# A change to a kernel

A Trainium2 kernel in Tile. Each change is traced through the code before it is run; then its result is given, and at the end why.

## The inputs

From the reference program:

~~~python
D_MODEL = 1024
BATCH = 1
SEQ = 256
DEPTH = 1
N_HEADS = 8
HEAD_DIM = 64
ATTN_WIDTH = N_HEADS * HEAD_DIM
MOBA_BLOCK = 256
MOBA_TOPK = 3
MOBA_Q_CHUNK = 64
POOL_WINDOWS = (2, 4, 8, 16)
POOL_GROUPS = len(POOL_WINDOWS)
POOL_WIDTH = D_MODEL // 2
POOL_GROUP_WIDTH = POOL_WIDTH // POOL_GROUPS
N_BRANCHES = 2
IN_WIDTH = 3 * ATTN_WIDTH + POOL_WIDTH + N_BRANCHES * D_MODEL
REL_BUCKETS = 32
REL_MAX_DIST = 128
N_EXPERT_GROUPS = 4
EXPERTS_PER_GROUP = 8
N_EXPERTS = N_EXPERT_GROUPS * EXPERTS_PER_GROUP
EXPERT_TOPK = 2
D_EXPERT = D_MODEL // 2
N_MOD = 6
EPS = 1e-6
NEG_INF = -1e30
V_DIM = 2 * HEAD_DIM
QK_WIDTH = N_HEADS * 2 * HEAD_DIM
ATTN_WIDTH_2 = N_HEADS * V_DIM
Q_BLOCK = 128
SUBLN_EPS = 1e-5
LRU_WIDTH = D_MODEL
LRU_BLOCKS = 16
LRU_BLOCK_W = LRU_WIDTH // LRU_BLOCKS
CONV_WIDTH = 4
LRU_C = 8.0
N_GROUPS = 4
N_EXPERTS_2 = N_GROUPS * EXPERTS_PER_GROUP
TOP_K_INNER = 2
EXPERT_FF = 512
ROUTER_BIAS_SCALE = 0.01
PLE_DIM = 256
NORM_EPS = 1e-6
def setup_inputs(seed=0):
    out = dict(first_inputs(seed))
    for name, value in second_inputs(seed + 1).items():
        if name != "x":
            out[name + "_2"] = value
    return out
def setup_inputs(seed=0):
    import zlib
    import numpy as np
    out = dict(_drawn_inputs(seed))
    spreads = {}
    factors = {'norm1_g': 3.501,
     'b_gate': 8.0,
     'b_router_group': 64.0,
     'b_router_expert': 11.591,
     'lam_q1_2': 14.945,
     'b_rg_2': 29.054,
     'b_ig_2': 8.0,
     'b_rt_group_2': 20.513,
     'b_rt_expert_2': 4.297,
     'g_ple_2': 6.898}
    for name, (base, spread) in spreads.items():
        noise = np.random.default_rng([zlib.crc32(name.encode()), seed]).standard_normal(out[name].shape)
        drawn = base * np.exp(spread * noise) if base else spread * noise
        out[name] = jnp.asarray(drawn.astype(out[name].dtype))
    for name, factor in factors.items():
        out[name] = (out[name] * factor).astype(out[name].dtype)
    return out
~~~

## The kernel

This version passes the check below. Parts that the changes do not touch are left out, as marked.

~~~python
import math
from contextlib import ExitStack
from itertools import islice
import numpy as np
import concourse.bass as bass
import concourse.tile as tile
from concourse import mybir
from concourse._compat import with_exitstack
F32 = mybir.dt.float32
F32R = mybir.dt.float32r
BF16 = mybir.dt.bfloat16
I32 = mybir.dt.int32
U32 = mybir.dt.uint32
AF = mybir.ActivationFunctionType
OP = mybir.AluOpType
X = mybir.AxisListType.X
PSUM = bass.MemoryType.PSUM
DRAM = bass.MemoryType.DRAM
P = 128
D = 1024
KC = D // P
T = 256
PIECE = 1024
PPC = 2
HALF = PIECE // 2
AHEAD = 4
CH = PIECE * PPC
NB8 = 20
NS = 3
NR = 36
E = 32
CAP = 64
XB = 4
NEG = -1e30
EPS = 1e-6
VEC = {}
def _vec_layout():
    o = 0
    for name, n in (("c", 8), ("b_ada", 48), ("norm1_g", 8), ("b_gate", 16), ("pool_scale", 4),
                    ("norm2_g", 8), ("norm_f_g", 8), ("g_mix", 8), ("b_conv", 8), ("w_conv", 32),
                    ("b_rg", 8), ("b_ig", 8), ("lru_lambda", 8), ("g_moe", 8), ("g_ple", 8),
                    ("g_final", 8), ("g_subln", 1), ("lam", 4)):
        VEC[name] = (o, n)
        o += n
    return o
NVEC = _vec_layout()
class Stream:
    def __init__(self, nc, pool, src, depth):
        self.nc, self.pool, self.src, self.depth = nc, pool, src, depth
        self.n = src.shape[0]
        self.tiles = {}
        self.next = 0
        self.pos = 0
    def floor(self, piece):
        c = piece // PPC
        while self.next < min(self.n, c + self.depth):
            t = self.pool.tile([P, CH], F32, tag="s8", name=f"ring{self.next}")
            self.nc.sync.dma_start(t, self.src[self.next])
            self.tiles[self.next] = t
            self.next += 1
    def at(self, piece, n=1):
        c, o = divmod(piece, PPC)
        assert o + n <= PPC
        return self.tiles[c][:, o * PIECE:(o + n) * PIECE]
    def take(self, n=1):
        i = self.pos
        self.pos += n
        return i
@with_exitstack
def two_blocks(ctx: ExitStack, tc: tile.TileContext, a, dbg=None):
    nc = tc.nc
    dbg = dbg or {}
    stop = dbg.get("stop")
    const = ctx.enter_context(tc.tile_pool(name="const", bufs=1))
    s8 = ctx.enter_context(tc.tile_pool(name="s8", bufs=NB8))
    q4 = ctx.enter_context(tc.tile_pool(name="q4", bufs=2))
    t2 = ctx.enter_context(tc.tile_pool(name="t2", bufs=7))
    t1 = ctx.enter_context(tc.tile_pool(name="t1", bufs=8))
    tiny = ctx.enter_context(tc.tile_pool(name="tiny", bufs=2))
    psy = ctx.enter_context(tc.tile_pool(name="psy", bufs=4, space=PSUM))
    pss = ctx.enter_context(tc.tile_pool(name="pss", bufs=4, space=PSUM))
    dram = ctx.enter_context(tc.tile_pool(name="dram", bufs=1, space=DRAM))
    ctx.enter_context(tc.manual_schedule())
    count = [0]
    def new(pool, shape, tag, dt=F32):
        count[0] += 1
        return pool.tile(shape, dt, tag=tag, name=f"{tag}_{count[0]}")
    def big(dt=F32):
        return new(s8, [P, KC, T], "s8", dt)
    def ybank():
        return new(psy, [P, 2, T], "y")
    def sbank(shape=(P, 512)):
        return new(pss, list(shape), "s")
# ... lines 94 to 97 left out
    def dump(name, src):
        if name in dbg:
            nc.gpsimd.dma_start(dbg[name], src)
    st = Stream(nc, s8, a["w_all"], NB8 - 8 - NS)
    vec = const.tile([P, NVEC], F32, name="vec")
    nc.sync.dma_start(vec, a["vec"])
    xT = big()
    nc.scalar.dma_start(xT, a["xT"])
    relb = const.tile([E, 8], F32, name="relb")
# ... lines 107 to 111 left out
    rbias = const.tile([P, 2, 36], F32, name="rbias")
    for i, n in enumerate(("rb1", "rb2")):
        src = a[n]
        nc.scalar.dma_start(rbias[:, i], bass.AP(tensor=src.tensor, offset=src.offset, ap=[[0, P], [1, 36]]))
    st.floor(0)
    def v(name, i=0, n=1):
        o = VEC[name][0]
        return vec[:, o + i:o + i + n]
    ident = const.tile([P, P], F32, name="ident")
    pool.memset(ident, 0.0)
    pool.affine_select(ident, ident, pattern=[[1, P]], compare_op=OP.not_equal, fill=1.0, base=0,
                       channel_multiplier=-1)
    flip = new(t1, [P, P], "t1")
    pool.memset(flip, 0.0)
    pool.affine_select(flip, flip, pattern=[[1, P]], compare_op=OP.not_equal, fill=1.0, base=1 - P,
                       channel_multiplier=1)
    mean = const.tile([P, KC, 2], F32, name="mean")
# ... lines 129 to 131 left out
    ones = const.tile([P, P], F32, name="ones")
    dve.memset(ones, 1.0)
    eps = const.tile([P, 2], F32, name="eps")
    dve.memset(eps[:, 0:1], EPS)
    dve.memset(eps[:, 1:2], 1e-5)
    before = const.tile([P, P], BF16, name="before")
    ones_b = const.tile([P, P], BF16, name="ones_b")
    dve.memset(ones_b, 1.0)
    pool.memset(before, 1.0)
    pool.affine_select(before, before, pattern=[[1, P]], compare_op=OP.is_gt, fill=0.0, base=0,
                       channel_multiplier=-1)
    causal = const.tile([P, T], F32, name="causal")
# ... lines 144 to 146 left out
    early = const.tile([P, 16], F32, name="early")
    pool.iota(early, pattern=[[1, 16]], base=1, channel_multiplier=0, allow_small_or_imprecise_dtypes=True)
    dve.reciprocal(early, early)
    islot = const.tile([P, XB, CAP], F32, name="islot")
    pool.iota(islot, pattern=[[T, XB], [1, CAP]], base=0, channel_multiplier=0,
              allow_small_or_imprecise_dtypes=True)
    slot = const.tile([P, T // CAP, E], F32, name="slot")
    for hh in range(2):
        pool.iota(slot[hh * CAP:(hh + 1) * CAP], pattern=[[CAP, T // CAP], [T, E]], base=0,
                  channel_multiplier=1, allow_small_or_imprecise_dtypes=True)
    erow = const.tile([P, E], F32, name="erow")
    pool.iota(erow, pattern=[[1, E]], base=0, channel_multiplier=0, allow_small_or_imprecise_dtypes=True)
    trow = const.tile([1, 2, E], BF16, name="trow")
    for i in range(2):
        dve.tensor_scalar(trow[:, i], erow[0:1], float(T), None, op0=OP.mult)
    down = const.tile([P, 4], F32, name="down")
    pool.iota(down, pattern=[[-1, 4]], base=4, channel_multiplier=0, allow_small_or_imprecise_dtypes=True)
    pow2 = const.tile([1, E], F32, name="pow2")
# ... lines 165 to 167 left out
    mod = const.tile([P, 48], F32, name="mod")
    warm = const.tile([P, 1], F32, name="warm")
    def table(func):
        act(warm, eps[:, 0:1], func)
    class Mean:
        def __init__(self, n=1):
            self.n = n
            self.ps = sbank([n, T])
        def add(self, sq, k):
            mm(self.ps, mean[:, k, 0:self.n], sq, start=(k == 0), stop=(k == KC - 1))
        def by_token(self):
            row = new(t1, [self.n, T], "t1")
            dve.tensor_copy(row, self.ps)
            tp = sbank([P, 2, self.n])
            for t in range(2):
                nc.tensor.transpose(tp[:, t], row[:, t * P:(t + 1) * P], ident[0:self.n, 0:self.n])
            return tp
    def square(src):
        sq = new(t1, [P, T], "t1")
        act(sq, src, AF.Square)
        return sq
    def rsqrt(src, e=0):
        r = new(tiny, [P, 2, 1], "rs")
        act(r, src, AF.Sqrt, bias=eps[:, e:e + 1])
        dve.reciprocal(r, r)
        return r
    def row_of(col):
        ps = sbank([P, T])
        for t in range(2):
            nc.tensor.transpose(ps[:, t * P:(t + 1) * P], col[:, t].to_broadcast([P, P]), ident)
        return ps
    def normed(h, cols, row, shift=None):
        ts = []
        def scaled(k):
            t = new(t1, [P, T], "t1")
            dve.scalar_tensor_tensor(t, xT[:, k], cols[:, k:k + 1], row, op0=OP.mult, op1=OP.mult)
            ts.append(t)
        scaled(0)
        for k in range(KC):
# ... lines 207 to 212 left out
            else:
                nc.scalar.copy(h[0][:, k], ts[k])
                (pool if k % 2 else dve).tensor_tensor(h[1][:, k], ts[k], h[0][:, k].bitcast(F32),
                                                       op=OP.subtract)
    def halves(h, l, src, scale=None):
        if scale is None:
            nc.scalar.copy(h, src)
            dve.tensor_tensor(l, src, h.bitcast(F32), op=OP.subtract)
        else:
            act(h, src, AF.Copy, scale=scale)
            dve.scalar_tensor_tensor(l, src, scale, h.bitcast(F32), op0=OP.mult, op1=OP.subtract)
    cut = {}
    def split(i, half):
        src = st.at(i)[:, half * HALF:(half + 1) * HALF]
        if half == 0:
            cut[i] = new(s8, [P, 2, 2, HALF], "s8", F32R)
        wh, wl = cut[i][:, half, 0], cut[i][:, half, 1]
        nc.scalar.copy(wh, src)
        dve.tensor_tensor(wl, src, wh.bitcast(F32), op=OP.subtract)
        return wh, wl
    def three(out, w, x, first, last):
        (wh, wl), (xh, xl) = w, x
        mm(out, wh, xh, start=first, stop=False, skip_group_check=True)
        mm(out, wh, xl, start=False, stop=False, skip_group_check=True)
        mm(out, wl, xh, start=False, stop=last, skip_group_check=True)
    back = []
    def tick():
        for g in list(back):
            if next(g, back) is back:
                back.remove(g)
    def drain():
        while back:
            tick()
    class Job:
        def __init__(self, n, prod, post=None, halved=True):
            self.i = st.take(n)
            self.n, self.prod, self.post, self.halved = n, prod, post, halved
    class Halves:
        def __init__(self, job, ready, ahead):
            self.job, self.ready, self.ahead = job, ready, ahead
        def __call__(self, half):
            self.ahead(self.job, half)
            return self.ready.pop((self.job, half))
    def run(jobs):
# ... lines 257 to 260 left out
        def ahead(job, half):
            n = where[job, half] + AHEAD if job else AHEAD
            while made[0] < min(n, len(units)):
                u = units[made[0]]
                ready[u] = split(u[0].i, u[1])
                made[0] += 1
        st.floor(jobs[0].i)
        ahead(None, 0)
        for n, j in enumerate(jobs):
            st.floor(j.i)
            j.prod(Halves(j, ready, ahead) if j.halved else st.at(j.i, j.n))
            if j.post:
                j.post()
            tick()
    def features(w, x, nk=KC, out=None, m=0):
        out = ybank()[:, 0] if out is None else out
        per = HALF // P
        for k in range(nk):
            half, o = divmod(m * nk + k, per)
            if o == 0 or k == 0 and m == 0:
                w.now = w(half)
            wh, wl = (t[:, o * P:(o + 1) * P] for t in w.now)
            three(out, (wh, wl), (x[0][:, k], x[1][:, k]), k == 0, k == nk - 1)
        return out
    def tokens(w, x, out, k0, width, first):
        per = HALF // width
        for half in range(2):
            wh, wl = w(half)
            for i in range(per):
                k = k0 + half * per + i
                c = slice(i * width, (i + 1) * width)
                for t in range(2):
                    s = slice(t * P, (t + 1) * P)
                    mm(out[t], x[0][:, k, s], wh[:, c], start=first(k, t), stop=False, skip_group_check=True)
                    mm(out[t], x[0][:, k, s], wl[:, c], start=False, stop=False, skip_group_check=True)
                    mm(out[t], x[1][:, k, s], wh[:, c], start=False, stop=(k == KC - 1), skip_group_check=True)
    def stats_later(m_acc, sq, k):
        def gen():
            yield
            m_acc.add(sq, k)
        back.append(gen())
    class Tokens:
        def __init__(self, wr):
            self.wr = wr
            self.tp = [[sbank() for q in range(2)] for t in range(2)]
            self.zq = new(psy, [P, 2, NR], "y")
            self.ss = new(tiny, [P, 2, 5], "ssq")
            self.rest = new(tiny, [P, 2], "rest")
        def chunk(self, k):
            q, i = divmod(k, 4)
            for t in range(2):
                nc.tensor.transpose(self.tp[t][q][:, i * P:(i + 1) * P], xT[:, k, t * P:(t + 1) * P], ident)
            for t in range(2):
                mm(self.zq[:, t], xT[:, k, t * P:(t + 1) * P], self.wr[:, k], start=(k == 0 and t == 0),
                   stop=(k == KC - 1), skip_group_check=True)
            if k % 2 or k == KC - 2:
                part = k // 2 if k < KC - 1 else 4
                c = slice((i - 1 if k % 2 and k < KC - 1 else i) * P, (i + 1) * P)
                for t in range(2):
                    junk = new(t1, [P, T], "t1")
                    act(junk[:, 0:c.stop - c.start], self.tp[t][q][:, c], AF.Square,
                        accum_out=self.ss[:, t, part:part + 1])
            if k == KC - 2:
                dve.tensor_reduce(self.rest, self.ss[:, :, 0:4], axis=X, op=OP.add)
                dve.tensor_scalar(self.rest, self.rest, 1.0 / D, EPS, op0=OP.mult, op1=OP.add)
        def later(self, k):
            def gen():
                yield
                self.chunk(k)
            back.append(gen())
        def root(self):
            r = new(tiny, [P, 2, 1], "rs")
            for t in range(2):
                act(r[:, t], self.ss[:, t, 4:5], AF.Sqrt, bias=self.rest[:, t:t + 1], scale=1.0 / D)
            dve.reciprocal(r, r)
            return r
    def moe(tok, gain, shift, rb, depth, late_jobs, hooks):
        def small(n, name):
            return new(tiny, [P, 2, n], name)
        def bc(x, n):
            return x.to_broadcast([P, 2, n])
        r = tok.root()
        cp = new(psy, [P, 3, E], "y")
        mm(cp[:, 0:2], ones_b[0:1, :], trow, start=True, stop=False, skip_group_check=True)
        z = new(t1, [P, 2, NR], "t1")
        for t in range(2):
            dve.scalar_tensor_tensor(z[:, t], tok.zq[:, t], r[:, t], rb, op0=OP.mult, op1=OP.add)
        h2h, h2l = (new(s8, [P, 2, D], "s8", F32R) for _ in range(2))
        turns = []
        for q in range(2):
            for t in range(2):
                s = slice(q * 512, (q + 1) * 512)
                act(h2h[:, t, s], tok.tp[t][q], AF.Copy, scale=r[:, t])
                turns.append((h2l[:, t, s], tok.tp[t][q], r[:, t], h2h[:, t, s].bitcast(F32)))
        table(AF.Exp)
        def low():
            out, tp, s, hi = turns.pop(0)
            dve.scalar_tensor_tensor(out, tp, s, hi, op0=OP.mult, op1=OP.subtract)
        zg = z[:, :, 0:4]
        gm = small(1, "gm")
        dve.tensor_reduce(gm, zg, axis=X, op=OP.max)
        go = small(4, "go")
        dve.tensor_tensor(go, zg, bc(gm, 4), op=OP.is_equal)
        dve.tensor_tensor(go, go, down[:, None, :].to_broadcast([P, 2, 4]), op=OP.mult)
        gf = small(1, "gf")
        dve.tensor_reduce(gf, go, axis=X, op=OP.max)
        dve.tensor_tensor(go, go, bc(gf, 4), op=OP.is_equal)
        dve.tensor_scalar(go, go, -NEG, NEG, op0=OP.mult, op1=OP.add)
        zm = new(t1, [P, 2, E], "t1")
        dve.tensor_tensor(zm.rearrange("p t (g e) -> p t g e", g=4),
                          z[:, :, 4:36].rearrange("p t (g e) -> p t g e", g=4),
                          go[:, :, :, None].to_broadcast([P, 2, 4, 8]), op=OP.add)
        m8 = small(8, "m8")
        i8 = new(tiny, [P, 2, 8], "i8", U32)
        for t in range(2):
            dve.max(m8[:, t], zm[:, t])
        for t in range(2):
            dve.max_index(i8[:, t], m8[:, t], zm[:, t])
        choice = new(tiny, [P, 2, 2, 1], "choice")
        dve.tensor_copy(choice.rearrange("p k t o -> p t (k o)"), i8[:, :, 0:2])
        oh = new(t1, [P, 2, 2, E], "t1")
        dve.tensor_tensor(oh, erow[:, None, None, :].to_broadcast([P, 2, 2, E]),
                          choice.to_broadcast([P, 2, 2, E]), op=OP.is_equal)
        both = new(t1, [P, 2, E], "t1", BF16)
        dve.tensor_tensor(both, oh[:, 0], oh[:, 1], op=OP.add)
        for i, w, t in ((0, before, 0), (1, before, 1), (1, ones_b, 0), (2, ones_b, 0), (2, ones_b, 1)):
            mm(cp[:, i], w, both[:, t], start=False, stop=True, skip_group_check=True)
        low()
        dve.tensor_tensor(oh, oh, cp[:, None, 0:2, :].to_broadcast([P, 2, 2, E]), op=OP.mult)
        keys = new(tiny, [P, 2, 2, 1], "keys")
        dve.tensor_reduce(keys, oh, axis=X, op=OP.add)
        def onehots(n, ncap, base, to=None):
            kb = keys
            if base:
                kb = to["kb"] if to else new(tiny, [P, 2, 2, 1], "kb")
                dve.tensor_scalar(kb, keys, float(-base), None, op0=OP.add)
            g = to["g"] if to else new(t2, [P, 2, n * ncap], "t2", F32R)
            for t in range(2):
                eq = to["eq"][:, :, 0:n * ncap] if to else new(t2, [P, 2, n * ncap], "t2")
                eq = eq.rearrange("p k (a b) -> p k a b", a=n)
                dve.tensor_tensor(eq, islot[:, None, :n, :ncap].to_broadcast([P, 2, n, ncap]),
                                  kb[:, :, t, :, None].to_broadcast([P, 2, n, ncap]), op=OP.is_equal)
                dve.tensor_tensor(g[:, t].rearrange("p (a b) -> p a b", a=n), eq[:, 0], eq[:, 1], op=OP.add)
            return g
        def gather(g, xg, ks, n, ps=None):
            ps = sbank() if ps is None else ps
            ps = ps[:, 0:len(ks) * n].rearrange("p (k n) -> p k n", n=n)
            for i, k in enumerate(ks):
                for t in range(2):
                    for h in (h2h, h2l):
                        mm(ps[:, i], h[:, t, k * P:(k + 1) * P], g[:, t], start=(t == 0 and h is h2h),
                           stop=(t == 1 and h is h2l), skip_group_check=True)
            for i, k in enumerate(ks):
                b = shift[:, k:k + 1] if shift is not None else None
                if k % 2 == 0:
                    act(xg[:, k], ps[:, i], AF.Copy if b is None else AF.Identity, scale=gain[:, k:k + 1],
                        **({} if b is None else {"bias": b}))
                elif b is None:
                    dve.tensor_scalar(xg[:, k], ps[:, i], gain[:, k:k + 1], None, op0=OP.mult)
                else:
                    dve.tensor_scalar(xg[:, k], ps[:, i], gain[:, k:k + 1], b, op0=OP.mult, op1=OP.add)
        def gate_up(xg, s, gu, k, between=None):
            ps = k["gu"]
            for c in range(KC):
                if c == 5 and between:
                    between()
                w = gu(c)
                for j in range(2):
                    mm(ps[j * CAP:(j + 1) * CAP], xg[:, c, s], w[:, j * 512:(j + 1) * 512],
                       start=(c == 0), stop=(c == KC - 1), skip_group_check=True)
        def silu(k):
            ps = k["gu"]
            act(k["sg"], ps[:, 0:T], AF.Silu)
            dve.tensor_tensor(k["ac"], k["sg"], ps[:, T:], op=OP.mult)
        def turn(k):
            for i in range(2):
                nc.tensor.transpose(k["tp"][:, i * P:(i + 1) * P], k["ac"][:, i * P:(i + 1) * P], ident)
            nc.scalar.copy(k["at"][:, 0], k["tp"][:, 0:P])
            dve.tensor_copy(k["at"][:, 1], k["tp"][:, P:2 * P])
        def selector(e, b, k):
            sc = slot[:, b, e:e + 1]
            eq = k["eq"]
            dve.tensor_scalar(eq, keyrow, sc, None, op0=OP.is_equal)
            dve.tensor_tensor(k["pk"], eq[:, 0], eq[:, 1], op=OP.add)
            dve.scalar_tensor_tensor(eq, keyrow, sc, wrow, op0=OP.is_equal, op1=OP.mult, accum_out=k["ws"])
        def project(dn, k):
            ps = k["dn"]
            for i in range(2):
                for j in range(2):
                    w = dn(2 * j + i)
                    for m in range(2):
                        mm(ps[m * CAP:(m + 1) * CAP], k["at"][:, i, j * CAP:(j + 1) * CAP],
                           w[:, m * 512:(m + 1) * 512], start=(i == 0 and j == 0), stop=(i == 1 and j == 1),
                           skip_group_check=True)
            halves(k["yh"], k["yl"], ps, k["ws"])
        def combine(k, first):
            for i in range(4):
                for half in ("yh", "yl"):
                    for m in range(2):
                        c = 4 * m + i
                        s = slice(m * CAP, (m + 1) * CAP)
                        mm(y[c // 2][:, c % 2], k[half][s, i * P:(i + 1) * P], k["pk"][s],
                           start=(first and half == "yh" and c % 2 == 0), stop=False, skip_group_check=True)
        ov = new(q4, [P, 2, 512], "q4", F32R)
        xa = new(q4, [P, 1024], "q4")
        extra = {"xg": xa[:, 0:512].rearrange("p (k c) -> p k c", k=KC), "yh": ov[:, 0], "yl": ov[:, 1]}
        ats = [x.rearrange("p (i n) -> p i n", i=2) for x in (xa[:, 512:768], xa[:, 768:1024], new(t1, [P, T], "t1"))]
        extra["g"] = new(t1, [P, 2, CAP], "t1", F32R)
        extra["pk"] = new(t1, [P, T], "t1", F32R)
        extra["ws"] = new(tiny, [P, 1], "wsx")
        extra["kb"] = new(tiny, [P, 2, 2, 1], "kbx")
        first = []
        for e in range(E):
            if e in late_jobs:
                late_jobs[e] = late_jobs[e]()
            first.append(st.take(12))
        xgs = {}
        def batch(b):
            xgs[b] = (big(), onehots(XB, CAP, b * XB * T))
        def part(b, q):
            xg, g = xgs[b]
            gather(g, xg, [2 * q, 2 * q + 1], XB * CAP)
        batch(0)
        while turns:
            low()
        for q in range(4):
            part(0, q)
        keyrow, wrow = new(t2, [P, 2, T], "t2"), new(t2, [P, 2, T], "t2")
        def rows(src, r, copy):
            rp = sbank([P, 2, T])
            for j in range(2):
                for t in range(2):
                    nc.tensor.transpose(rp[:, j, t * P:(t + 1) * P], src[:, j, t].to_broadcast([P, P]), ident)
            copy(r, rp)
        over = new(tiny, [1, 4], "over", I32)
        for i in range(2):
            ob = new(tiny, [1, E], "ob")
            dve.scalar_tensor_tensor(ob, cp[0:1, 2], float((i + 1) * CAP), pow2, op0=OP.is_gt, op1=OP.mult)
            of = new(tiny, [1, 2], "of")
            dve.tensor_reduce(of, ob.rearrange("p (a b) -> p a b", a=2), axis=X, op=OP.add)
            dve.tensor_copy(over[:, 2 * i:2 * i + 2], of)
        rows(keys, keyrow, nc.scalar.copy)
        ge = small(4, "ge")
        dve.tensor_tensor(ge, zg, bc(gm, 4), op=OP.subtract)
        act(ge, ge, AF.Exp)
        ed = small(1, "ed")
        dve.tensor_tensor(ed, m8[:, :, 1:2], m8[:, :, 0:1], op=OP.subtract)
        act(ed, ed, AF.Exp)
        table(AF.Silu)
        gs = small(1, "gs")
        dve.tensor_reduce(gs, ge, axis=X, op=OP.add)
        ws2 = new(tiny, [P, 2, 2, 1], "ws2")
        w1 = ws2[:, 0]
        dve.tensor_scalar(w1, ed, 1.0, None, op0=OP.add)
        dve.tensor_tensor(w1, w1, gs, op=OP.mult)
        dve.reciprocal(w1, w1)
        dve.tensor_tensor(ws2[:, 1], w1, ed, op=OP.mult)
        regs = [nc.values_load(over[0:1, i:i + 1], min_val=0, max_val=65535) for i in range(4)]
        y = [ybank() for _ in range(4)]
        late = None
        st.depth = depth
        for e in range(E):
            p0 = first[e]
            if e == E - 2:
                st.depth = min(depth, NB8 - 8 - NS)
            if e in hooks:
                hooks[e]()
            if e in late_jobs:
                run(late_jobs[e])
            st.floor(p0)
            if e == E - 1:
                table(AF.Sqrt)
            gu = lambda k: st.at(p0 + k)
            dn = lambda f: st.at(p0 + KC + f)
            b, i = divmod(e, XB)
            k = {"eq": new(t2, [P, 2, T], "t2"), "pk": new(t1, [P, T], "t1", F32R),
                 "ws": new(tiny, [P, 1], "ws"), "gu": sbank(), "sg": new(t1, [P, T], "t1"),
                 "ac": new(t1, [P, T], "t1"), "e": e}
            k["tp"] = sbank()
            k["at"] = new(t1, [P, 2, P], "t1")
            k["dn"] = sbank()
            def other(b):
                return {**k, **extra, "at": ats[b - 1]}
            def more_in(b):
                x = other(b)
                onehots(1, CAP, e * T + b * CAP, x)
                for q in range(4):
                    gather(x["g"], x["xg"], [2 * q, 2 * q + 1], CAP, x["tp"])
                gate_up(x["xg"], slice(0, CAP), gu, x)
                silu(x)
                turn(x)
            def more_out(b):
                x = other(b)
                selector(e, b, x)
                project(dn, x)
                combine(x, False)
            def beyond(f):
                w, bit = divmod(e, 16)
                with tc.If(((regs[w] >> bit) & 1) == 1):
                    f(1)
                    with tc.If(((regs[2 + w] >> bit) & 1) == 1):
                        f(2)
                        f(3)
            beyond(more_in)
            gate_up(xgs[b][0], slice(i * CAP, (i + 1) * CAP), gu, k,
                    (lambda: rows(ws2, wrow, nc.scalar.copy)) if e == 0 else None)
            st.floor(p0 + KC)
            if i == 0 and b + 1 < E // XB:
                batch(b + 1)
            selector(e, 0, k)
            silu(k)
            if b + 1 < E // XB:
                part(b + 1, i)
            turn(k)
            if e:
                beyond(more_out)
            if late:
                combine(late, False)
            k["yh"], k["yl"] = new(t2, [P, 512], "t2", F32R), new(t2, [P, 512], "t2", F32R)
            project(dn, k)
            if e == 0:
                combine(k, True)
                beyond(more_out)
            late = k if e else None
        combine(late, False)
        return y
    c32 = const.tile([P, KC, 32], F32, name="c32")
    act(v("c", 0, 8), v("c", 0, 8), AF.Silu)
    dve.tensor_copy(c32, v("c", 0, 8)[:, :, None].to_broadcast([P, KC, 32]))
    ms = Mean()
    for k in range(KC):
        ms.add(square(xT[:, k]), k)
    r1 = rsqrt(ms.by_token())
    bp = sbank()
    relb8 = const.tile([E, 8], F32, name="relb8")
    dve.tensor_scalar(relb8, relb, 8.0, None, op0=OP.mult)
    mm(bp[0:8, 0:384], relb8, onehot, start=True, stop=True)
    brow = new(t2, [8, 384], "t2")
    dve.tensor_copy(brow[:, 0:T], bp[0:8, 0:T])
    dve.memset(brow[:, T:384], 8.0 * NEG)
    bd = dram.tile([8, 384], F32, name="bd")
    nc.gpsimd.dma_start(bd, brow)
    bsrc = bd[:]
    flipped = new(s8, [P, 8, T], "s8")
    nc.gpsimd.dma_start(flipped, bass.AP(tensor=bsrc.tensor, offset=bsrc.offset, ap=[[1, P], [384, 8], [1, T]]))
    toep = new(s8, [P, 8, T], "s8")
    ada_ps = {}
    def ada_jobs(b):
        def prod(k):
            def f(w):
                if k == 0:
                    ada_ps[b] = sbank()
                for j in range(4):
                    mm(ada_ps[b][32 * j:32 * j + 32], c32[:, k], w[:, j * 512:(j + 1) * 512],
                       start=(k == 0), stop=(k == KC - 1), skip_group_check=True)
            return f
        def post():
            rows = new(t2, [P, 512], "t2")
            dve.tensor_copy(rows, ada_ps[b])
            tp = sbank()
            for i in range(4):
                nc.tensor.transpose(tp[:, i * P:(i + 1) * P], rows[:, i * P:(i + 1) * P], ident)
            o = VEC["b_ada"][0] + 16 * b
            dve.tensor_tensor(mod[:, 16 * b:16 * b + 16].rearrange("p (j i) -> p i j", i=4),
                              tp.rearrange("p (i j r) -> p i j r", i=4, j=4)[:, :, :, 0],
                              vec[:, o:o + 16].rearrange("p (j i) -> p i j", i=4), op=OP.add)
        for k in range(KC):
            yield Job(2, prod(k), post if k == KC - 1 else None, halved=False)
    run(list(ada_jobs(0)))
    shift1, scale1, gate1, shift2, scale2, gate2 = (mod[:, 8 * i:8 * i + 8] for i in range(6))
    gs1 = const.tile([P, 8], F32, name="gs1")
    dve.scalar_tensor_tensor(gs1, scale1, 1.0, v("norm1_g", 0, 8), op0=OP.add, op1=OP.mult)
    h = (big(F32R), big(F32R))
    normed(h, gs1, row_of(r1), shift1)
    dump("h1h", h[0].bitcast(F32))
    dump("h1l", h[1].bitcast(F32))
    qk = new(s8, [P, 2, 4, T], "s8")
    vu = new(q4, [P, 2, 512], "q4")
    po = new(s8, [P, 2, 4, T], "s8", F32R)
    oo = new(s8, [P, 2, 4, T], "s8", F32R)
    poolw = packa[:, 0:512].rearrange("p (g d) -> p g d", g=4)
    jobs = []
    def pool_branch(g, ups):
        w = (2, 4, 8, 16)[g]
        ue = new(t2, [P, 272], "t2")
        pool.memset(ue[:, 0:16], 0.0)
        nc.scalar.copy(ue[:, 16:272], ups)
        cur, lo, sh = ue, 0, 1
        while sh < w:
            nx = new(t2, [P, 272], "t2")
            lo += sh
            pool.tensor_tensor(nx[:, lo:272], cur[:, lo:272], cur[:, lo - sh:272 - sh], op=OP.add)
            cur = nx
            sh *= 2
        d = new(t1, [P, T], "t1")
        dve.scalar_tensor_tensor(d, cur[:, 16:272], 1.0 / w, ue[:, 16:272], op0=OP.mult, op1=OP.subtract)
        dve.tensor_tensor(cur[:, 16:16 + w], cur[:, 16:16 + w], early[:, 0:w], op=OP.mult)
        dve.tensor_tensor(d[:, 0:w], cur[:, 16:16 + w], ue[:, 16:16 + w], op=OP.subtract)
        yield
        pp = sbank([P, T])
        mm(pp, poolw[:, g], d, start=True, stop=True)
        yield
        halves(po[:, 0, g], po[:, 1, g], pp, v("pool_scale", g))
    def u_job(g):
        s = {}
        def prod(w):
            s["ps"] = features(w, h)
        return Job(1, prod, lambda: back.append(pool_branch(g, s["ps"])))
    def qk_job(i, m):
        s = {}
        def prod(w):
            s["ps"] = features(w, h)
        def post():
            (nc.scalar.copy if m % 2 else dve.tensor_copy)(qk[:, i, m], s["ps"])
            if i == 1:
                unflip(m)
        return Job(1, prod, post)
    vps = []
    def v_job(q):
        def prod(w):
            if q == 0:
                vps.extend([sbank(), sbank()])
            tokens(w, h, vps, 2 * q, 512, lambda k, t: k == 0)
        def post():
            nc.scalar.copy(vu[:, 0], vps[0])
            dve.tensor_copy(vu[:, 1], vps[1])
            back.append(attention1())
        return Job(1, prod, post if q == 3 else None)
    def scores(qa, ka, bias):
        out = []
        for i in range(2):
            r = slice(64 * i, 64 * i + 64)
            ps = sbank([P, 384])
            mm(ps[:, 0:P], qa[r, 0:P], ka[r, 0:P], start=True, stop=True, skip_group_check=True)
            mm(ps[:, P:384], qa[r, P:T], ka[r, :], start=True, stop=True, skip_group_check=True)
            out.append(ps)
        yield
        es = []
        mns, sms = new(tiny, [P, 2, 2], "mn"), new(tiny, [P, 2, 2], "sm")
        for i in range(2):
            lg = new(t2, [P, 384], "t2")
            mn, sm = mns[:, i], sms[:, i]
            bi = bias(i)
            for t, s, bs in ((0, slice(0, P), bi[:, P:T]), (1, slice(P, 384), bi)):
                dve.tensor_tensor_reduce(lg[:, s], out[i][:, s], bs, -0.125, 3e38, op0=OP.add, op1=OP.min,
                                         accum_out=mn[:, t:t + 1])
                act(lg[:, s], lg[:, s], AF.Exp, bias=mn[:, t:t + 1], scale=-1.0, accum_out=sm[:, t:t + 1])
            es.append((lg, sm))
        yield
        return es
    def turned(lg):
        tp = sbank([P, 384])
        nc.tensor.transpose(tp[:, 0:P], lg[:, 0:P], ident)
        nc.tensor.transpose(tp[:, P:T], lg[:, P:T], ident)
        nc.tensor.transpose(tp[:, T:384], lg[:, T:384], ident)
        return tp
    def attention1():
        for pr in range(4):
            es = yield from scores(qk[:, 0, pr], qk[:, 1, pr], lambda i: toep[:, 2 * pr + i])
            for lg, sm in es:
                r = new(tiny, [P, 2], "rc")
                dve.reciprocal(r, sm)
                dve.tensor_scalar(lg[:, 0:P], lg[:, 0:P], r[:, 0:1], None, op0=OP.mult)
                dve.tensor_scalar(lg[:, P:384], lg[:, P:384], r[:, 1:2], None, op0=OP.mult)
            yield
            pts = []
            for i, (lg, sm) in enumerate(es):
                tp = turned(lg)
                pt = new(t2, [P, 384], "t2")
                (nc.scalar.copy if i else dve.tensor_copy)(pt, tp)
                pts.append(pt)
            yield
            ps = sbank([P, T])
            for i, pt in enumerate(pts):
                r = slice(64 * i, 64 * i + 64)
                c = slice((2 * pr + i) * 64, (2 * pr + i) * 64 + 64)
                mm(ps[r, :], vu[:, 0, c], pt[:, 0:T], start=True, stop=False, skip_group_check=True)
                mm(ps[r, P:T], vu[:, 1, c], pt[:, T:384], start=False, stop=True, skip_group_check=True)
            halves(oo[:, 0, pr], oo[:, 1, pr], ps)
            yield
    def unflip(q):
        fp = ybank()
        mm(fp, flip, flipped[:, 2 * q:2 * q + 2], start=True, stop=True)
        (nc.scalar.copy if q % 2 else dve.tensor_copy)(toep[:, 2 * q:2 * q + 2], fp)
    jobs += [u_job(g) for g in range(4)]
    jobs += [qk_job(0, m) for m in range(4)] + [qk_job(1, m) for m in range(4)]
# ... lines 747 to 749 left out
    def branch_jobs(col, src, last):
        for m in range(0, KC, 2):
            s = {}
            def prod_b(w, s=s, m=m):
                if last and m == 0:
                    drain()
                s["y"] = ybank()
                for i in range(2):
                    features(w, (src[:, 0], src[:, 1]), nk=4, out=s["y"][:, i], m=i)
            def prod_z(w, s=s, i=0):
                if i == 0:
                    s["z"] = ybank()
                features(w, h, out=s["z"][:, i])
            def post(s=s, m=m):
                if not mixed:
                    mixed.append(big())
                if last and not mixh:
                    mixh.extend([big(F32R), big(F32R)])
                for i in range(2):
                    g = new(t1, [P, T], "t1")
                    act(g, s["z"][:, i], AF.Sigmoid, bias=v("b_gate", col * 8 + m + i))
                    if not last:
                        dve.tensor_tensor(mixed[0][:, m + i], g, s["y"][:, i], op=OP.mult)
                    else:
                        dve.tensor_tensor(g, g, s["y"][:, i], op=OP.mult)
                        dve.tensor_tensor(g, g, mixed[0][:, m + i], op=OP.add)
                        halves(mixh[0][:, m + i], mixh[1][:, m + i], g)
            yield Job(1, lambda w, f=prod_z: f(w, i=0))
            yield Job(1, lambda w, f=prod_z: f(w, i=1))
            yield Job(1, prod_b, post)
    for b, col, src, last in ((1, 1, po, False), (2, 0, oo, True)):
# ... lines 781 to 786 left out
    gs2 = const.tile([P, 8], F32, name="gs2")
    def router1():
        dve.scalar_tensor_tensor(gs2, scale2, 1.0, v("norm2_g", 0, 8), op0=OP.add, op1=OP.mult)
        t = new(t2, [P, KC, NR], "t2")
        dve.tensor_tensor(t, wr1, shift2[:, :, None].to_broadcast([P, KC, NR]), op=OP.mult)
        s = new(tiny, [P, NR], "sw")
        dve.tensor_reduce(s, t.rearrange("p k r -> p r k"), axis=X, op=OP.add)
        dve.tensor_tensor(wr1, wr1, gs2[:, :, None].to_broadcast([P, KC, NR]), op=OP.mult)
        ps = sbank([P, NR])
        mm(ps, ones, s, start=True, stop=True)
        dve.tensor_tensor(rbias[:, 0], rbias[:, 0], ps, op=OP.add)
    def out_job(m, gate, after):
        def prod(w):
            if m == 0:
                st.depth = NB8 - 3 - NS
                table(AF.Sqrt)
                router1()
                acc["tok"] = Tokens(wr1)
            acc[m] = features(w, mixh)
        def post():
            if gate is not None:
                dve.scalar_tensor_tensor(xT[:, m], acc[m], gate[:, m:m + 1], xT[:, m], op0=OP.mult, op1=OP.add)
            else:
                dve.tensor_tensor(xT[:, m], acc[m], xT[:, m], op=OP.add)
            acc["tok"].later(m)
# ... lines 812 to 821 left out
    lam = const.tile([P, 4], F32, name="lam")
    gsub = const.tile([P, 1], F32, name="gsub")
    sp = const.tile([P, 2, 8], F32, name="sp")
    gg = const.tile([P, 8], F32, name="gg")
# ... lines 826 to 869 left out
    normed(h, gg, row_of(r2))
    rowx = new(t1, [P, T], "t1")
    nc.scalar.copy(rowx, row_of(r1))
    def new_x():
        for k in range(KC):
            dve.scalar_tensor_tensor(xT[:, k], xT[:, k], v("norm_f_g", k), rowx, op0=OP.mult, op1=OP.mult)
            yield
# ... lines 877 to 888 left out
    def conv_gates(m, ps):
# ... lines 890 to 894 left out
        pool.memset(xr[:, 0:3], 0.0)
        nc.scalar.copy(xr[:, 3:T + 3], ps)
        xc = new(t1, [P, T], "t1")
        dve.tensor_scalar(xc, xr[:, 0:T], v("w_conv", m), v("b_conv", m), op0=OP.mult, op1=OP.add)
        for j in range(1, 4):
# ... lines 900 to 911 left out
    def scan(half):
        rg, u = lru["rg"], lru["u"]
        for i in range(4):
            m = 4 * half + i
            act(u[:, i], rg[:, 0, i], AF.Tanh, scale=sp[:, 0, m:m + 1])
            act(rg[:, 0, i], rg[:, 0, i], AF.Exp, scale=sp[:, 1, m:m + 1])
            a2 = new(t1, [P, T], "t1")
            pool.tensor_tensor(a2, rg[:, 0, i], rg[:, 0, i], op=OP.mult)
            dve.scalar_tensor_tensor(u[:, i], a2, 1.0, u[:, i], op0=OP.add, op1=OP.mult)
# ... lines 921 to 928 left out
    def xr_job(m):
        s = {}
        def prod(w):
            s["ps"] = features(w, h)
        return Job(1, prod, lambda: back.append(conv_gates(m, s["ps"])))
    def gr_job(m):
        s = {}
        def prod(w):
            s["ps"] = features(w, h)
        def post():
            g = new(t1, [P, T], "t1")
            if m % 4 == 0:
                drain()
            act(g, s["ps"], AF.Gelu_apprx_tanh)
            dve.tensor_tensor(g, g, lru["h", m // 4][:, 1, m % 4], op=OP.mult)
            halves(lr[0][:, m], lr[1][:, m], g)
        return Job(1, prod, post)
    o_all = new(s8, [P, 2, 8, P], "s8")
    ss = const.tile([P, 2, 8], F32, name="ss")
    def head(hd, qkt, vt, i):
        es = yield from scores(qkt[:, i], qkt[:, 2 + i], lambda c: causal)
        (e0, s0), (e1, s1) = es
        r = new(tiny, [P, 4], "rc4")
# ... lines 952 to 958 left out
        tp = turned(e0)
        at = new(t2, [P, 384], "t2")
        (nc.scalar.copy if hd % 2 else dve.tensor_copy)(at, tp)
        yield
        ps = sbank([P, 2, P])
        c = slice(i * P, (i + 1) * P)
        mm(ps[:, 0], at[:, 0:P], vt[:, 0, c], start=True, stop=True, skip_group_check=True)
        mm(ps[:, 1], at[:, P:T], vt[:, 0, c], start=True, stop=False, skip_group_check=True)
        mm(ps[:, 1], at[:, T:384], vt[:, 1, c], start=False, stop=True, skip_group_check=True)
        for t in range(2):
            junk = new(t1, [P, P], "t1")
            act(junk, ps[:, t], AF.Square, accum_out=ss[:, t, hd:hd + 1])
        dve.tensor_copy(o_all[:, :, hd], ps)
        yield
    def pair_jobs(pr):
        s = {}
        def prod(w, n):
            if n == 0:
                s["qk"] = new(q4, [P, 4, T], "q4")
            s["ps"] = features(w, h)
        def post(n):
            (nc.scalar.copy if n % 2 else dve.tensor_copy)(s["qk"][:, n], s["ps"])
        def prod_v(w, q):
            if q == 0:
                s["vp"] = ybank()
            tokens(w, h, [s["vp"][:, t] for t in range(2)], 4 * q, T, lambda k, t: k == 0 and t == 0)
        def post_v():
            vt = new(t2, [P, 2, T], "t2")
            dve.tensor_copy(vt, s["vp"])
            back.extend(head(2 * pr + i, s["qk"], vt, i) for i in range(2))
        return ([Job(1, lambda w, n=n: prod(w, n), lambda n=n: post(n)) for n in range(4)]
                + [Job(1, lambda w: prod_v(w, 0)), Job(1, lambda w: prod_v(w, 1), post_v)])
    for half in range(2):
        jobs += [xr_job(4 * half + m) for m in range(4)]
# ... lines 993 to 998 left out
    def scale_heads():
        drain()
        r = new(tiny, [P, 2, 8], "ssr")
        act(r, ss, AF.Sqrt, bias=eps[:, 1:2], scale=1.0 / P)
        dve.reciprocal(r, r)
        for t in range(2):
            for hd in range(8):
                dve.tensor_scalar(o_all[:, t, hd], o_all[:, t, hd], r[:, t, hd:hd + 1], None, op0=OP.mult)
    def turn_heads():
        obr["h"] = (big(F32R), big(F32R))
        for q in range(4):
            tp = sbank([P, 2, T])
            for i in range(2):
                for t in range(2):
                    nc.tensor.transpose(tp[:, i, t * P:(t + 1) * P], o_all[:, t, 2 * q + i], ident)
            c = slice(2 * q, 2 * q + 2)
            halves(obr["h"][0][:, c], obr["h"][1][:, c], tp, gsub)
    def mix_jobs(src, last):
        out = []
        for m in range(KC):
            s = {}
            def prod_z(w, s=s):
                s["y"] = ybank()
                features(w, h, out=s["y"][:, 1])
            def prod_b(w, s=s):
                features(w, src(), out=s["y"][:, 0])
            def post(s=s, m=m):
                if m == 0:
                    if not last:
                        mix2["m"] = big()
                    else:
                        mix2["h"] = (big(F32R), big(F32R))
                g = new(t1, [P, T], "t1")
                act(g, s["y"][:, 1], AF.Sigmoid)
                if not last:
# ... lines 1034 to 1043 left out
        return out
    jobs += mix_jobs(lambda: lr, False) + mix_jobs(lambda: obr["h"], True)
    pp = {}
    def load_second():
        st.depth -= 1
        pp["T"] = new(s8, [P, 2, T], "s8")
        nc.gpsimd.dma_start(pp["T"], a["pT"])
    def pp_job(i):
        def prod(w):
# ... lines 1053 to 1057 left out
            for j in range(4):
# ... lines 1059 to 1062 left out
                if j % 2:
                    (nc.scalar.copy if i else dve.tensor_copy)(pp["x"][:, m - 1:m + 1], acc["pp"])
        return Job(1, prod)
    wr2 = packb[:, 1024:1024 + KC * NR].rearrange("p (k r) -> p k r", k=KC)
    def out2_job(m):
        def prod(w):
            if m == 0:
                st.depth = NB8 - 3 - NS
                table(AF.Sqrt)
                dve.tensor_tensor(wr2, wr2, v("g_moe", 0, 8)[:, :, None].to_broadcast([P, KC, NR]), op=OP.mult)
                acc["tok"] = Tokens(wr2)
            acc[m] = features(w, mix2["h"])
        def post():
            dve.tensor_tensor(xT[:, m], acc[m], xT[:, m], op=OP.add)
            acc["tok"].later(m)
        return Job(1, prod, post)
# ... lines 1079 to 1082 left out
    if stop == "x3":
        return
    y = moe(acc["tok"], v("g_moe", 0, 8), None, rbias[:, 1], NB8 - 5, {30: lambda: [pp_job(0), pp_job(1)]},
            {27: load_second})
    ms = Mean()
# ... lines 1088 to 1092 left out
    dump("x4", xT)
    rowg = new(t1, [P, T], "t1")
    nc.scalar.copy(rowg, row_of(rsqrt(ms.by_token())))
    def gate_job(m):
        s = {}
        def prod(w):
            s["ps"] = features(w, h)
        def post():
            g = new(t1, [P, T], "t1")
            dve.tensor_tensor(g, s["ps"], rowg, op=OP.mult)
            act(g, g, AF.Sigmoid)
            dve.tensor_tensor(g, g, pp["x"][:, m], op=OP.mult)
            dve.tensor_tensor(xT[:, m], xT[:, m], g, op=OP.add)
            if m == 0:
                acc["ms"] = Mean()
            stats_later(acc["ms"], square(xT[:, m]), m)
# ... lines 1109 to 1116 left out
def _feat(w, cols, nk=KC):
    return w.reshape(nk, P, -1)[:, :, cols].transpose(1, 0, 2)
def _pieces(i):
    out = []
    def add(x):
        out.append(np.asarray(x, np.float32).reshape(P, -1))
    def tile_of(m, base=0):
        return slice(base + m * P, base + (m + 1) * P)
    wa = i["w_ada"][0]
    def ada(b, ks=range(KC)):
        for k in ks:
            add(wa[k * P:(k + 1) * P, 2048 * b:2048 * (b + 1)])
# ... lines 1129 to 1136 left out
    def branch(b, col, w):
        for m in range(0, KC, 2):
            add(_feat(wi, tile_of(m, 2048 + 1024 * col)))
            add(_feat(wi, tile_of(m + 1, 2048 + 1024 * col)))
            add(np.stack([_feat(w, tile_of(m + j), 4) for j in range(2)], 1))
            if m in (2, 6):
                ada(b, range(4) if m == 2 else range(4, 8))
# ... lines 1144 to 1147 left out
    def experts(wg, wu, wd, late):
        for e in range(E):
            if e in late:
                late[e]()
            g, u = (w[e].reshape(KC, P, 2, T) for w in (wg, wu))
            add(np.stack([g, u], 3).transpose(1, 0, 2, 3, 4))
            add(wd[e].reshape(4, P, D).transpose(1, 0, 2))
    experts(i["w_expert_gate"][0], i["w_expert_up"][0], i["w_expert_down"][0], {})
    w2 = i["w_in_2"][0]
    def pair(pr):
        for base in (0, 1024):
            for j in range(2):
                add(_feat(w2, tile_of(2 * pr + j, base)))
        for q in range(2):
            add(w2.reshape(KC, P, -1)[4 * q:4 * q + 4, :, 2048 + 256 * pr:2048 + 256 * (pr + 1)].transpose(1, 0, 2))
# ... lines 1163 to 1177 left out
    def ple():
        for q in range(2):
            add(np.stack([_feat(wp, tile_of(4 * q + j), 2) for j in range(4)], 1))
# ... lines 1181 to 1197 left out
def _cols(x):
    return np.asarray(x, np.float32).reshape(-1, P).T
def _buckets():
    n = np.arange(T)
    nf = np.maximum(n, 1).astype(np.float32)
    large = 16 + (np.log(nf / np.float32(16)) / np.float32(math.log(8.0)) * np.float32(16)).astype(np.int32)
    b = np.where(n < 16, n, np.minimum(large, 31))
    out = np.zeros((E, 384), np.float32)
    for i in range(T):
        out[b[T - 1 - i], i] = 1.0
    return out
# ... lines 1209 to 1211 left out
    def put(name, x):
        o, n = VEC[name]
        vec[:x.shape[0], o:o + n] = x
# ... lines 1215 to 1239 left out
def kernel(**inputs):
# ... lines 1241 to 1244 left out
    args = {k: nc.dram_tensor(f"in_{k}", x.shape, mybir.dt.from_np(x.dtype), kind="ExternalInput").ap()
            for k, x in arrays.items()}
    args["out"] = nc.dram_tensor("out_0_dram", (P, KC, T), F32, kind="ExternalOutput").ap()
# ... lines 1248 to 1253 left out
~~~

## The check

Each version is built for the chip and then run in the instruction-level simulator with its race detector on. The run must end, and the outputs must be finite and agree with the reference within bounds. A version can fail by a data race, a semaphore race, a deadlock, NaN or inf, wrong values, a read of memory that it has not written, or a refusal by the build. The simulator fills memory that was never written with NaN and refuses most reads of bytes that still belong to an earlier tile. Tile gives a tile its slot at its first write; tiles of one tag take their slots in the order in which the code first writes them, while other ready work may be reordered; a deadlock over slots is found when the kernel is built. The race detector takes semaphore waits and drains, with what follows from them, as order. Queue order serves between TensorE's matmuls and transposes, except in the row-tile case below; on another engine it does not order a compute instruction's write after an earlier compute instruction's read, whatever the distance. It also counts as data races, when nothing orders them, two engines on one PSUM bank and 32-partition quadrant, reads included; two matmuls from different row tiles of one tiling mode into one bank and quadrant; and two Pool instructions in which different Q7 cores both read or both write the same 16 partitions, the cores being counted from each operand's start partition. A wait on an engine's compute instruction covers its earlier compute instructions. Most reads of SBUF or PSUM bytes last written under another tensor's name are refused, padding included.

## Change 1, to the kernel above

~~~diff
--- before.py
+++ after.py
@@ -422,8 +422,8 @@
         def gate_up(xg, s, gu, k, between=None):
             ps = k["gu"]
             for c in range(KC):
-                if c == 5 and between:
-                    between()
+                if c in (between or {}):
+                    between[c]()
                 w = gu(c)
                 for j in range(2):
                     mm(ps[j * CAP:(j + 1) * CAP], xg[:, c, s], w[:, j * 512:(j + 1) * 512],
@@ -462,9 +462,7 @@
                         mm(y[c // 2][:, c % 2], k[half][s, i * P:(i + 1) * P], k["pk"][s],
                            start=(first and half == "yh" and c % 2 == 0), stop=False, skip_group_check=True)
         ov = new(q4, [P, 2, 512], "q4", F32R)
-        xa = new(q4, [P, 1024], "q4")
-        extra = {"xg": xa[:, 0:512].rearrange("p (k c) -> p k c", k=KC), "yh": ov[:, 0], "yl": ov[:, 1]}
-        ats = [x.rearrange("p (i n) -> p i n", i=2) for x in (xa[:, 512:768], xa[:, 768:1024], new(t1, [P, T], "t1"))]
+        extra = {"xg": new(q4, [P, KC, CAP], "q4"), "yh": ov[:, 0], "yl": ov[:, 1]}
         extra["g"] = new(t1, [P, 2, CAP], "t1", F32R)
         extra["pk"] = new(t1, [P, T], "t1", F32R)
         extra["ws"] = new(tiny, [P, 1], "wsx")
@@ -539,31 +537,26 @@
             k["tp"] = sbank()
             k["at"] = new(t1, [P, 2, P], "t1")
             k["dn"] = sbank()
-            def other(b):
-                return {**k, **extra, "at": ats[b - 1]}
-            def more_in(b):
-                x = other(b)
+            def more(b):
+                x = {**k, **extra, "gu": k["dn"]}
                 onehots(1, CAP, e * T + b * CAP, x)
                 for q in range(4):
                     gather(x["g"], x["xg"], [2 * q, 2 * q + 1], CAP, x["tp"])
+                selector(e, b, x)
                 gate_up(x["xg"], slice(0, CAP), gu, x)
                 silu(x)
                 turn(x)
-            def more_out(b):
-                x = other(b)
-                selector(e, b, x)
                 project(dn, x)
                 combine(x, False)
-            def beyond(f):
+            def beyond():
                 w, bit = divmod(e, 16)
                 with tc.If(((regs[w] >> bit) & 1) == 1):
-                    f(1)
+                    more(1)
                     with tc.If(((regs[2 + w] >> bit) & 1) == 1):
-                        f(2)
-                        f(3)
-            beyond(more_in)
+                        more(2)
+                        more(3)
             gate_up(xgs[b][0], slice(i * CAP, (i + 1) * CAP), gu, k,
-                    (lambda: rows(ws2, wrow, nc.scalar.copy)) if e == 0 else None)
+                    {3: beyond} if e else {5: lambda: rows(ws2, wrow, nc.scalar.copy)})
             st.floor(p0 + KC)
             if i == 0 and b + 1 < E // XB:
                 batch(b + 1)
@@ -572,15 +565,13 @@
             if b + 1 < E // XB:
                 part(b + 1, i)
             turn(k)
-            if e:
-                beyond(more_out)
             if late:
                 combine(late, False)
             k["yh"], k["yl"] = new(t2, [P, 512], "t2", F32R), new(t2, [P, 512], "t2", F32R)
             project(dn, k)
             if e == 0:
                 combine(k, True)
-                beyond(more_out)
+                beyond()
             late = k if e else None
         combine(late, False)
         return y
~~~

### Trace

1. Hunks in order.
 - `gate_up`: `between` becomes a dict from chunk index to callable.
 - `extra`: `xa` and `ats` go. `extra["xg"]` becomes its own q4 tile [P, 8, 64] and one t1 tile goes.
 - `more_in` and `more_out` merge into `more(b)`, with `"gu": k["dn"]` and `at` now `k["at"]`. PSUM banks are `k["dn"]`, `k["tp"]` and `y`.
 - `beyond` takes no argument. For e >= 1 it runs before chunk 3 of the main `gate_up`; at e = 0, key 5 holds the `rows` call.
 - `beyond(more_out)` before `combine(late, False)` goes. At e = 0, `beyond()` runs after `combine(k, True)`. The s8 ring pieces it reads are `gu(0..7)` and `dn(0..3)`.

2. Dict lookup: `if c in (between or {})` with `between=None`, as in `more`, gives an empty dict and no call. For e = 5 the main call fires at c = 3 only. For e = 0, c = 5 fires `rows`. No recursion arises.

3. q4: `xg` is 8*64*4 = 2048 bytes in a slot whose largest tiles are 4096 bytes. `ov` and `xg` take the two slots. `gather` writes `xg[:, k]` for k = 0..7 before `gate_up` reads it, under that same name. This closes.

4. Open accumulation for e >= 1: the group in `k["gu"]` has had c = 0, 1, 2 when `more` starts. Does any matmul with start=True clear its bits? `more` writes `k["tp"]` (gather, transposes), `k["dn"]` (gate_up, project) and `y` with start=False. The Trainium skill's PSUM page limits a `first_mm` clear to the written bank and quadrants. Two live tiles own different banks, so the main sum survives.

5. Does `k["dn"]` in two roles break? `silu(x)` reads `ps` = dn into `sg` and `ac`, and `turn` reads `ac`. `project` then restarts the bank with start=True at i = 0, j = 0 for each 64-row half. Tile orders that write after the `silu` reads. `halves` reads dn with `k["ws"]` overridden by `extra["ws"]`, written by `selector(e, b, x)` beforehand. `selector` overwrites `eq` only after `onehots` has read it. The body is sound when executed.

6. pss slots, bufs=4. For e >= 1 the first writes run gu (c = 0), tp (gather in the If), dn (gate_up in the If), then the `part` bank. That is four live at most, with the earlier expert's banks read out by then. At e = 0 the order is gu, rows, the part bank, tp, dn; `rows` is copied out at once. This closes.

7. t2 slots, bufs=7: keyrow, wrow, eq, late yh and yl, batch g and its eq make seven at `batch`; the batch's eq falls free after use before the current yh and yl. t1, bufs=8: extra g and pk, late pk, sg, ac, at and pk make seven. Both hold.

8. `y` for e >= 1: `combine(x, False)` may precede `combine(late, False)`. `combine(k, True)` at e = 0 has already started all four banks, and addition order does not matter beyond rounding.

9. Weights for e >= 1: `dn(f)` reads pieces p0+8..p0+11 before `st.floor(p0 + KC)`. `st.floor(p0)` issues chunks below p0//2 + depth, and depth is at least 9 in the second `moe`, above the six or seven chunks of an expert. The loads exist. All gu readers inside `more` precede `floor(p0 + KC)`, so chunk release is no later than the main `gate_up`.

10. Weights for e = 0: `beyond()` now stands after `st.floor(p0 + KC)`, `batch(1)`, `part(1, 0)` and `project`. The old late call, `more_out`, touched only `dn`; the new `more` calls `gate_up(x["xg"], ..., gu, x)`, reading `st.at(p0 + 0..7)`. Can those chunks stay live that long? Take the second `moe`, whose call passes depth = NB8 - 5 = 15. Call c0 = p0 // 2.
 - Before the floor the live s8 tiles are xT, h2h, h2l and xgs[0][0], which is 4. xT is updated later through `y`, and h2h/h2l are read by later gathers.
 - `st.floor(p0)` brings in chunks c0..c0+14, 15 tiles. The total is 19 of NB8 = 20.
 - `st.floor(p0 + KC)` runs `while self.next < c + depth` with c = c0 + 4, so chunks c0+15..c0+18 are requested. The first takes the last free slot; the other three need three released chunks.
 - `batch(1)` makes another `big()`, first written by `gather` in `part(1, 0)`. It comes after those four in tag order, so it needs a fourth release.

11. Which tiles can be released there? Every read of c0..c0+3 by the main `gate_up` is done. But `more(1)`, `more(2)` and `more(3)` at e = 0 still read pieces p0..p0+7, later in the code. A release depends on all accessors, those in the If included. Chunks c0+4 onward hold `dn` or later experts' weights, with readers still ahead. If p0 is odd, c0+4 is still shared with the remaining pieces, so nothing improves.

12. Following the wait: the ScalarE write `act(xg[:, k], ps[:, i], ...)` for xgs[1] waits for a slot, hence for the PE reads of c0..c0+3 in `more`. Those stand later in the order fixed by `tc.manual_schedule()`, and they need `x["xg"]`, half of which the same ScalarE stream writes after the blocked `act`. The cycle closes on itself. Live demand before `beyond()` is 4 + 19 + 1 = 24 tiles against 20 slots. Runtime overflow bits do not matter, since the If's instructions are traced at build.

13. In the old order `beyond(more_in)` held all gu reads ahead of the floor, so c0..c0+3 supplied the four slots and the count ended at exactly 20. The depth given to the first `moe` is in lines left out; the second alone fixes the finding.

14. Ranking: steps 4 to 9 leave no race or wrong value in the e >= 1 path. The e = 0 placement makes a slot cycle on every schedule, met while the kernel is built. The forecast is a deadlock over s8 slots.

Verdict before the run: it deadlocks (chance of passing: 5 in 100).

### Result

The version deadlocked.

~~~text
DeadlockException: Deadlock detected!
Tile ring64_2557 (needed by I-2558, InstDMACopy from kernel.py::58) is waiting for a slot of tag 's8' of pool 's8' (bufs=20); all of that tag's slots are held by ring48_1953, ring49_1959, ring50_1965, ring51_1971, ring52_1985, ring53_2035, ring54_2037, ring55_2039, ring56_2041, ring57_2043, ring58_2080, ring59_2156, ring60_2232, ring61_2520, ring62_2522, ring63_2555, s8_1_85, s8_251_2327, s8_252_2328, s8_269_2372.
If the tiles on a line above must be live at the same time, raise bufs= for their tag or give some of them another tag.
  line 1239, in kernel: with tile.TileContext(nc) as tc:
~~~

## Trying a fix

Steps 10 to 12 found this fault. The message shows it in the first `moe`: `ring48` to `ring63`, with four `s8_` tiles, hold all 20 slots. `ring64` waits for `ring48`, whose e = 0 reads in `beyond()` come later. The floor must follow those reads.

~~~diff
--- before.py
+++ after.py
@@ -558,5 +558,6 @@
             gate_up(xgs[b][0], slice(i * CAP, (i + 1) * CAP), gu, k,
                     {3: beyond} if e else {5: lambda: rows(ws2, wrow, nc.scalar.copy)})
-            st.floor(p0 + KC)
+            if e:
+                st.floor(p0 + KC)
             if i == 0 and b + 1 < E // XB:
                 batch(b + 1)
@@ -573,4 +574,5 @@
                 combine(k, True)
                 beyond()
+                st.floor(p0 + KC)
             late = k if e else None
         combine(late, False)
~~~

Before the moved floor, four fixed tiles, fifteen ring chunks and the new `xgs[1]` tile make exactly 20. After `beyond()` the four oldest chunks have no later reader, so the four requested chunks get slots. `dn` pieces are already loaded by `st.floor(p0)`. The risks are that exact total, and a second fault in the new If inside `gate_up`, which has not been built past e = 0. Counts there hold, so passing is likely. Chance of passing: 84 in 100.

The patched version passed the check.

The run confirms that moving expert 0's request behind `beyond()` frees the slots, and that no further fault stops the check; the patched version was not run on a chip. The patch cures the fault for the check. It keeps the merged `more` and gives up only the earlier issue of four chunk loads at e = 0. A smaller `st.depth` during expert 0 could also leave room, but no run tried that.

## Why change 1 failed

The deciding rule is that a tag's tiles are first written in code order and a slot frees only after all its tile's accessors, here the last reader. Its first half is among the check's stated slot rules, and the message agrees with both halves. Before the change, `beyond(more_in)` read the gate and up pieces ahead of `st.floor(p0 + KC)`, and of the streamed pieces the late `more_out` read only those of `dn`.

On a chip. The build stops while the instructions are being ordered, so no program exists and nothing reaches a chip.

The trace in hindsight. Steps 10 to 12 decided it, and the runs bear them out. The demand of 24 against 20 in step 12 stands, as does the 20 of step 13.

The trace worked on the second `moe`, because the first call's depth is in left-out lines. The message's ring numbers point to the first `moe`, since its 32 experts alone stream 192 chunks and the second must start beyond them; `s8_1` is `xT` in both. With ring48 as c0 and ring63 as the first chunk of the second floor, its depth is 15 too. That the second would also stop was not run. The patched version settles steps 4 to 9 for the check only on the paths that ran: the merged `more` inside the open group builds, and nothing on those paths stopped the run.

To carry over. When a reader of streamed tiles moves later in the code, inside an `If` or not, count the tag's slots at every prefetch and every new tile of the same tag now standing before it, with the tiles it reads still held.
